# A change to a kernel

A Trainium2 kernel in raw Bass. Each change is traced through the code before it is run; then its result is given, and at the end why.

## The inputs

From the reference program:

~~~python
D_MODEL = 1024
BATCH = 1
SEQ = 1024
DEPTH = 1
D_MIX = D_MODEL
A_GROUPS = 8
A_GROUP_DIM = 64
A_WIDTH = A_GROUPS * A_GROUP_DIM
A_CONV = 3
DN_HEADS = 4
DN_HEAD_DIM = 128
DN_WIDTH = DN_HEADS * DN_HEAD_DIM
DN_CONV = 4
CHUNK = 64
D_FF = 2816
FF_CONV = 3
P_IN = 3 * A_WIDTH + 4 * DN_WIDTH + 2 * DN_HEADS
N_MOD = 6
EPS = 1e-6
kernel_name = "hybrid_shortconv_gdn_convffn_adaln"
_drawn_inputs = setup_inputs
def setup_inputs(seed: int = 0) -> dict:
    key = jax.random.key(seed)
    ks = jax.random.split(key, 20)
    f32 = jnp.float32
    def nrm(k, shape, s):
        return jax.random.normal(k, shape, f32) * s
    def gain(k, shape):
        return 1.0 + 0.02 * jax.random.normal(k, shape, f32)
    dt = jnp.exp(jax.random.uniform(ks[10], (DEPTH, DN_HEADS), f32, math.log(1e-3), math.log(1e-1)))
    return {
        'x': nrm(ks[0], (BATCH, SEQ, D_MODEL), 1.0),
        'c': nrm(ks[1], (BATCH, D_MODEL), 1.0),
        'ada_w': nrm(ks[2], (DEPTH, D_MODEL, N_MOD * D_MODEL), 0.5 * D_MODEL ** -0.5),
        'ada_b': nrm(ks[3], (DEPTH, N_MOD * D_MODEL), 0.02),
        'norm1_w': gain(ks[4], (DEPTH, D_MODEL)),
        'w_in': nrm(ks[5], (DEPTH, D_MODEL, P_IN), D_MODEL ** -0.5),
        'conv_a_w': nrm(ks[6], (DEPTH, A_CONV, A_WIDTH), A_CONV ** -0.5),
        'norm_a_w': gain(ks[7], (DEPTH, A_WIDTH)),
        'conv_qkv_w': nrm(ks[8], (DEPTH, DN_CONV, 3 * DN_WIDTH), DN_CONV ** -0.5),
        'a_log': jnp.log(jax.random.uniform(ks[9], (DEPTH, DN_HEADS), f32, 1.0, 16.0)),
        'dt_bias': dt + jnp.log(-jnp.expm1(-dt)),
        'norm_dn_w': gain(ks[11], (DEPTH, DN_HEAD_DIM)),
        'w_out': nrm(ks[12], (DEPTH, D_MIX, D_MODEL), D_MIX ** -0.5),
        'norm2_w': gain(ks[13], (DEPTH, D_MODEL)),
        'w_up': nrm(ks[14], (DEPTH, D_MODEL, 2 * D_FF), D_MODEL ** -0.5),
        'conv_ff_w': nrm(ks[15], (DEPTH, FF_CONV, 2 * D_FF), FF_CONV ** -0.5),
        'w_down': nrm(ks[16], (DEPTH, D_FF, D_MODEL), D_FF ** -0.5),
        'norm_f_w': gain(ks[17], (D_MODEL,)),
    }
def setup_inputs(seed=0):
    import zlib
    import numpy as np
    out = dict(_drawn_inputs(seed))
    spreads = {}
    factors = {'norm1_w': 6.676,
     'norm_a_w': 8.0,
     'a_log': 3.026,
     'norm_dn_w': 8.0,
     'norm2_w': 8.0,
     'norm_f_w': 2.887}
    for name, (base, spread) in spreads.items():
        noise = np.random.default_rng([zlib.crc32(name.encode()), seed]).standard_normal(out[name].shape)
        drawn = base * np.exp(spread * noise) if base else spread * noise
        out[name] = __import__('jax').numpy.asarray(drawn.astype(out[name].dtype))
    for name, factor in factors.items():
        out[name] = (out[name] * factor).astype(out[name].dtype)
    return out
~~~

## The kernel

This version passes the check below. Parts that the changes do not touch are left out, as marked.

~~~python
import math
from contextlib import ExitStack
import concourse.bass as bass
from concourse import mybir
F32 = mybir.dt.float32
F32R = mybir.dt.float32r
ALU = mybir.AluOpType
ACT = mybir.ActivationFunctionType
AX_X = mybir.AxisListType.X
P = 128
KIB = 1024
BANK = 512
def ds(start, n):
    return bass.ds(start, n)
def build_program(nc, x, c, ada_w, ada_b, norm1_w, w_in, conv_a_w, norm_a_w, conv_qkv_w, a_log,
                  dt_bias, norm_dn_w, w_out, norm2_w, w_up, conv_ff_w, w_down, norm_f_w, out):
    L, D = x.shape[1], x.shape[2]
# ... lines 18 to 20 left out
    NH = a_log.shape[1]
    KT = D // P
    TT = L // P
# ... lines 24 to 28 left out
    LEVELS = 7
    assert (L, D, AT, NH, DNW) == (1024, 1024, 4, 4, NH * P) and FT % 2 == 0
    ctx = ExitStack()
    with ctx:
        base = 16512 + 64
        def sb(name, offset, shape, dt=F32):
            return nc.alloc_sbuf_tensor_at(name, [P] + shape, dt, offset=offset)
        o_h = base
        o_q, o_k, o_v, o_z = (base + (64 + 16 * n) * KIB for n in range(4))
        o_a = base + 128 * KIB
        o_w = base + 144 * KIB
# ... lines 40 to 47 left out
        def small(name, shape, dt=F32):
            n = 4 * math.prod(shape)
            t = sb(name, cursor[0], shape, dt)
            cursor[0] += (n + 31) // 32 * 32
            assert cursor[0] <= 229344, cursor
            return t
        ident = small("ident", [P])
        ones = small("ones", [P])
        causal = small("causal", [P])
        group_ones = small("group_ones", [P])
        level_mask = sb("level_mask", o_w + 52 * KIB, [LEVELS, P])
# ... lines 59 to 61 left out
        col_a = small("col_a", [NA_ROWS])
        col_b = small("col_b", [NB_ROWS])
        col_c = small("col_c", [NC_ROWS])
        mod = small("mod", [NMOD * KT])
        c_act = small("c_act", [KT])
        scale1 = small("scale1", [KT])
        scale2 = small("scale2", [KT])
        eps_col = small("eps_col", [1])
        one_col = small("one_col", [1])
        qscale_col = small("qscale_col", [1])
        neg_dn_w = small("neg_dn_w", [1])
        ss = small("ss", [TT])
        var = small("var", [TT])
        rstd = small("rstd", [TT])
        ba = small("ba", [TT, 2 * NH])
        w_ba = small("w_ba", [KT, 2 * NH])
        gate_rows = small("gate_rows", [2, NH])
# ... lines 79 to 86 stand in the diff
        rows_a = sb("rows_a", o_w + 24 * KIB, [P])
# ... lines 88 to 93 stand in the diff
        hf = sb("hf", o_w + 36 * KIB, [KT, BANK])
        WSLOTS = 3
        w_split = sb("w_split", o_w, [WSLOTS, 2, KT, P], F32R)
        w_raw = sb("w_raw", o_w + 24 * KIB, [WSLOTS, KT, P])
# ... lines 98 to 103 stand in the diff
        kc = dn("kc", 0)
        gb_lt = dn("gb_lt", 1)
        egb = dn("egb", 2)
# ... lines 107 to 109 left out
        mlev = sb("mlev", o_w + 12 * KIB, [LEVELS - 1, NH, P])
# ... lines 111 to 119 left out
        osq = sb("osq", o_w + 52 * KIB, [L])
        wo_split = [sb("wo_split_a", o_w, [4, 2, D], F32R), None]
        wo_split_q = sb("wo_split_q", o_q, [2, 2, D], F32R)
        wo_split_z = sb("wo_split_z", o_z, [2, 2, D], F32R)
        wo_raw = sb("wo_raw", o_w + 32 * KIB, [3, D])
# ... lines 125 to 128 left out
        hf2 = sb("hf2", o_a + 8 * KIB, [2, KT, P])
        wg_split = sb("wg_split", o_w, [2, KT, P], F32R)
        wu_split = sb("wu_split", o_w + 8 * KIB, [2, KT, P], F32R)
        wd_split = sb("wd_split", o_w + 16 * KIB, [2, 2, D], F32R)
        act_split = sb("act_split", o_q, [2, 2, L], F32R)
        wg_raw = sb("wg_raw", o_w + 32 * KIB, [KT, P])
        wu_raw = sb("wu_raw", o_w + 36 * KIB, [KT, P])
        wd_raw = sb("wd_raw", o_w + 40 * KIB, [D])
        gate2_row = sb("gate2_row", o_w + 44 * KIB, [D])
        cg = sb("cg", o_z, [L])
        cu = sb("cu", o_z + 4 * KIB, [L])
        normf_row = sb("normf_row", o_z + 8 * KIB, [D])
        ps = ctx.enter_context(nc.psum_tensor("ps", [P, 8, BANK], F32))
        def bank(n, count=1, width=None):
            v = ps[:, n:n + count, :].rearrange("p b n -> p (b n)")
            return v if width is None else v.rearrange("p (q n) -> p q n", n=width)
        def sem(name):
            return ctx.enter_context(nc.semaphore(name))
        def sems(name, count):
            return [sem(f"{name}{n}") for n in range(count)]
# ... lines 149 to 163 stand in the diff
            ba_mm = sem("ba_mm")
            dn_over = sem("dn_over")
            wo_raw_in = sems("wo_raw_in", 3)
# ... lines 167 to 172 left out
            wd_lo = sem("wd_lo")
            normf_in = sem("normf_in")
            y_ready = sem("y_ready")
# ... lines 176 to 182 stand in the diff
            dn_kg = sem("dn_kg")
            dn_qd = sem("dn_qd")
            dn_lt = sem("dn_lt")
# ... lines 186 to 196 left out
            wd_gated = sem("wd_gated")
            wd_hi = sem("wd_hi")
            act_hi = sem("act_hi")
# ... lines 200 to 206 stand in the diff
            norm_hf = sem("norm_hf")
            gates_in = sem("gates_in")
            gate_act = sem("gate_act")
# ... lines 210 to 222 left out
            z_taken = sems("z_taken", 2)
# ... lines 224 to 255 left out
            up_tile_mm = sem("up_tile_mm")
            act_ready = sem("act_ready")
            x2_mlp = sem("x2_mlp")
# ... lines 259 to 266 stand in the diff
            dn_g_step = sem("dn_g_step")
            dn_d_step = sem("dn_d_step")
# ... lines 269 to 300 left out
        N1, N2, NF = 0, TT, 2 * TT
        UNITS = 2 * KT
# ... lines 303 to 308 stand in the diff
            half = u // KT
            return store[:, half * TH:(half + 1) * TH, part, u % KT, :]
        def hf_unit(u):
            return hf[:, u % KT, :].rearrange("p (t n) -> p t n", n=P)
        AX, AC, AB, Q, K, V, Z = range(7)
        NPOS = 7
        W_BASE = [2 * AW, AW, 0, 3 * AW, 3 * AW + DNW, 3 * AW + 2 * DNW, 3 * AW + 3 * DNW]
# ... lines 316 to 322 stand in the diff
        def x_in(tt):
# ... lines 324 to 333 stand in the diff
            return (wo_split_q if k < 6 else wo_split_z)[:, k % 2, :, :]
        block = ctx.enter_context(nc.Block())
        @block.sync
        def _(sp):
# ... lines 338 to 344 stand in the diff
            sp.dma_start(rows_a[C_ADAB:C_ADAB + NMOD * KT, :], rows(ada_b)).then_inc(s.rows_in, 16)
            sp.dma_start(rows_a[C_NA:C_NA + AT, :], rows(norm_a_w)).then_inc(s.rows_in, 16)
# ... lines 347 to 350 left out
                         conv_qkv_w.rearrange("o t (r n) -> (o t r) n", n=P)).then_inc(s.rows_in, 16)
            sp.dma_start(rows_b[C_FF2:C_FF2 + 2 * FT, :],
# ... lines 353 to 361 stand in the diff
            sp.dma_start(w_ba[:, :, :], win_v[:, :, nba:nba + 2 * NH]).then_inc(s.w_ba_in, 16)
            sp.dma_start(gate_rows[:, 0, :], a_log.to_broadcast([P, NH])).then_inc(s.gate_rows_in, 16)
            sp.dma_start(gate_rows[:, 1, :], dt_bias.to_broadcast([P, NH])).then_inc(s.gate_rows_in, 16)
            def wait(sem, value):
                sp.wait_ge(sem, value)
                if not isinstance(value, int):
                    sp.sem_inc(s.sp_past_wait, 1)
            def load_w(pos, j):
                slot = W_SLOT[pos]
                columns = win_v[:, :, W_BASE[pos]:W_BASE[pos] + NH * P][:, :, ds(j * P, P)]
# ... lines 372 to 383 stand in the diff
            def projection_loads(j, last):
                for pos in range(1, NPOS):
                    load_w(pos, j)
                    for b in ADA_AFTER[pos - 1]:
# ... lines 388 to 399 stand in the diff
            sp.wait_ge(s.dn_over, 1)
            for k in range(3):
                sp.dma_start(wo_raw[:, k, :], wout_v[:, k, :]).then_inc(s.wo_raw_in[k], 16)
            for tt in range(0, TT, 2):
                sp.dma_start(x2[:, tt:tt + 2, :], x_pairs[:, tt:tt + 2, :]).then_inc(x_in(tt), 16)
# ... lines 405 to 430 left out
        def _(pool):
# ... lines 432 to 446 left out
            ov = ones[:, :].rearrange("p (a n) -> p a n", n=GROUP)
# ... lines 448 to 453 left out
            for lev in range(LEVELS):
# ... lines 455 to 463 left out
            def split_lo(w, hi, lo, wait, n, done):
                pool.wait_ge(wait, n)
                pool.tensor_tensor(lo, w, hi.bitcast(F32), ALU.subtract).then_inc(done, 1)
# ... lines 467 to 479 stand in the diff
                proj_round(j, False)
            proj_round(NH - 1, True)
            def dn_part(n, slot):
# ... lines 483 to 486 left out
                pool.tensor_tensor(kg[:, slot, :, :], kc[:, :, :], egb[:, :, :], ALU.mult).then_inc(s.dn_kg, 1)
                pool.tensor_tensor(qd[:, slot, :, :], q_t[:, :, ds(n * P, P)], egb[:, :, :],
                                   ALU.mult).then_inc(s.dn_qd, 1)
                pool.wait_ge(s.dn_lt, n + 1)
                if not (isinstance(n, int) and n == 0):
                    pool.wait_ge(s.dn_p, n * (LEVELS - 1))
                for lev in range(1, LEVELS):
                    pool.tensor_tensor(mlev[:, lev - 1, :, :], gb_lt[:, :, :],
                                       level_mask[:, lev:lev + 1, :].to_broadcast([P, NH, P]),
                                       ALU.mult).then_inc(s.dn_m, 1)
# ... lines 497 to 509 left out
            def wo_tile(k):
# ... lines 511 to 513 left out
                pool.tensor_tensor(wo_raw[:, k % 3, :], wo_raw[:, k % 3, :], gate_row[:, :],
                                   ALU.mult).then_inc(s.wo_gated, 1)
# ... lines 516 to 529 left out
            def down_tile(f, slot):
                pool.wait_ge(s.wd_raw_in, 16 * (f + 1))
                pool.wait_ge(s.gate_row_ready, 2)
                pool.tensor_tensor(wd_raw[:, :], wd_raw[:, :], gate2_row[:, :], ALU.mult).then_inc(s.wd_gated, 1)
# ... lines 534 to 543 left out
            def mlp_pair(i, last):
                for u in range(2):
                    f = 2 * i + u
                    more = not (last and u == 1)
# ... lines 548 to 557 left out
        def _(act):
            def wait(sem, value):
                act.wait_ge(sem, value)
                if not isinstance(value, int):
                    act.sem_inc(s.act_past_wait, 1)
            def proj_hi(pos, j, free=None):
                slot = W_SLOT[pos]
# ... lines 565 to 571 stand in the diff
            def root(pair):
                wait(s.norm_inv, N1 + 2 * pair + 2)
                act.activation(rstd[:, 2 * pair:2 * pair + 2], var[:, 2 * pair:2 * pair + 2],
                               ACT.Sqrt).then_inc(s.norm_rstd, 2)
            for tt in range(TT):
                wait(x_in(tt), 16)
# ... lines 578 to 584 left out
            for u in range(UNITS):
                wait(s.norm_hf, u + 1)
                act.activation(unit(h, 0, u), hf_unit(u), ACT.Copy).then_inc(s.norm_hi, 1)
            wait(s.gates_in, 1)
            act.activation(tmp_g[:, :, :], tmp_g[:, :, :], ACT.Exp).then_inc(s.gate_act, 1)
            act.activation(beta[:, :, :], ba[:, :, 0:NH], ACT.Exp, scale=-1.0).then_inc(s.gate_act, 1)
# ... lines 591 to 593 left out
            act.activation(tmp_g[:, :, :], tmp_g[:, :, :], ACT.Ln, bias=one_col[:, 0:1]).then_inc(s.gate_act, 1)
            def tap(dst, src, weights, col, done):
                act.activation(dst, src, ACT.Copy, scale=weights[:, ds(col, 1)]).then_inc(done, 1)
# ... lines 597 to 606 left out
            def proj_round(j, last):
                proj_hi(AC, j, j * NPOS)
                wait(s.tile_mm, j * NPOS + 1)
                act.activation(flat(a_t, j), bank(T_BANK[AX], 2), ACT.Copy).then_inc(s.ax_taken, 1)
# ... lines 611 to 650 left out
            def dn_alone_start(n, slot):
# ... lines 652 to 659 left out
                act.activation(gb_lt[:, :, :], g[:, ds(n, 1), :].rearrange("p a h -> p (a h)").unsqueeze(2)
                               .to_broadcast([P, NH, P]), ACT.Copy).then_inc(s.dn_gb, 1)
                act.activation(kc[:, :, :], k_t[:, :, ds(n * P, P)], ACT.Copy).then_inc(s.dn_kc, 1)
# ... lines 663 to 671 left out
            def dn_first_t(n):
                wait(s.dn_t1, n + 1)
                act.activation(tm[:, :, :], bank(4, 1, P), ACT.Copy).then_inc(s.dn_t1_copied, 1)
            def dn_level(n, lev):
                wait(s.dn_p, n * (LEVELS - 1) + lev)
                act.activation(pm[:, :, :], bank(1, 1, P), ACT.Copy).then_inc(s.dn_pm, 1)
            def dn_vc(n):
# ... lines 679 to 682 left out
                act.activation(vc[:, :, :], v_t[:, :, ds(n * P, P)], ACT.Copy).then_inc(s.dn_vc, 1)
            def dn_rr(n):
                wait(s.dn_r, n + 1)
                act.activation(rr[:, :, :], bank(5, 1, P), ACT.Copy).then_inc(s.dn_rr, 1)
            def dn_o(n):
                wait(s.dn_o, n + 1)
                act.activation(q_t[:, :, ds(n * P, P)], bank(7, 1, P), ACT.Copy).then_inc(s.dn_o_copied, 1)
            def dn_step(n, slot, alone, dep):
# ... lines 691 to 700 left out
                if dep:
                    dn_o(n - 1)
                if alone:
# ... lines 704 to 712 stand in the diff
                dn_step(2 * i + 1, 1, True, True)
                act.activation(h[:, :, 0, ds(i, 1), :].rearrange("p t a n -> p (a t) n"),
                               a_t[:, ds(i, 1), :].rearrange("p a (t n) -> p (a t) n", n=P),
                               ACT.Copy).then_inc(s.ya_hi, 1)
                dn_step(2 * i + 2, 0, True, True)
            dn_step(TT - 1, 1, True, True)
            act.activation(h[:, :, 0, AT - 1, :], a_t[:, AT - 1, :].rearrange("p (t n) -> p t n", n=P),
                           ACT.Copy).then_inc(s.ya_hi, 1)
            dn_step(TT, 0, False, True)
            def wo_hi_part(k):
                wait(s.wo_gated, k + 1)
                act.activation(wo_part(k)[:, 0, :], wo_raw[:, k % 3, :], ACT.Copy).then_inc(s.wo_hi, 1)
            wait(s.gate_mm, 1)
            act.activation(gate_row[:, :], bank(2, 2), ACT.Copy).then_inc(s.gate_row_ready, 1)
            wait(s.dn_o_copied, TT)
            for hd in range(NH):
# ... lines 729 to 737 left out
                act.activation(h[:, :, 0, AT + hd, :], q_t[:, hd, :].rearrange("p (t n) -> p t n", n=P),
                               ACT.Copy).then_inc(s.yb_hi, 1)
# ... lines 740 to 744 left out
            act.activation(wg_split[:, 0, :, :], wg_raw[:, :, :], ACT.Copy).then_inc(s.wg_hi, 1)
            wait(s.wu_raw_in, 16)
            act.activation(wu_split[:, 0, :, :], wu_raw[:, :, :], ACT.Copy).then_inc(s.wu_hi, 1)
# ... lines 748 to 763 left out
            def mlp_pair(i, first, last):
                for u in range(2):
# ... lines 766 to 777 left out
                    act.activation(wd_split[:, u, 0, :], wd_raw[:, :], ACT.Copy).then_inc(s.wd_hi, 1)
                    wait(s.up_tile_mm, f + 1)
                    tap(cu[:, :], bank(2, 2), col_b, C_FF2 + FT + f, s.ff_tapped)
                    if more:
                        wait(s.wu_raw_in, 16 * (f + 2))
                        act.activation(wu_split[:, 0, :, :], wu_raw[:, :, :], ACT.Copy).then_inc(s.wu_hi, 1)
                    wait(s.act_ready, f + 1)
                    act.activation(act_split[:, u, 0, :], cg[:, :], ACT.Copy).then_inc(s.act_hi, 1)
# ... lines 786 to 798 left out
        def _(dve):
# ... lines 800 to 803 left out
            def inverse_ms(tt, count, tiles=1):
                cols = slice(tt, tt + tiles)
                dve.wait_ge(s.norm_ss, count)
                dve.tensor_scalar(var[:, cols], ss[:, cols], 1.0 / D, EPS, ALU.mult,
                                  ALU.add).then_inc(s.norm_ms, tiles)
                dve.wait_ge(s.norm_ms, count)
                dve.reciprocal(var[:, cols], var[:, cols]).then_inc(s.norm_inv, tiles)
            def norm1_rows(pair):
                dve.wait_ge(s.norm_rstd, N1 + 2 * pair + 2)
                for tt in (2 * pair, 2 * pair + 1):
                    dve.tensor_scalar(x_rows(tt), x_rows(tt), rstd[:, tt:tt + 1], None,
                                      ALU.mult).then_inc(s.norm_xn, 1)
            for pair in range(TT // 2):
                inverse_ms(2 * pair, N1 + 2 * pair + 2, 2)
# ... lines 818 to 823 stand in the diff
            dve.wait_ge(s.mod_step, 1)
            dve.scalar_tensor_tensor(out=scale1[:, :], in0=mod[:, SC1:SC1 + KT], scalar=1.0,
                                     in1=col_a[:, C_N1:C_N1 + KT], op0=ALU.add,
                                     op1=ALU.mult).then_inc(s.mod_step, 1)
            dve.wait_ge(s.mod_step, 2)
            for u in range(UNITS + 2):
# ... lines 830 to 837 stand in the diff
                        dve.wait_ge(s.norm_lo if u % 2 == 0 else s.norm_lo_odd, (u - KT) // 2 + 1)
                    dve.tensor_scalar(hf[:, k, :], bank(2 + u % TURN_BANKS), scale1[:, k:k + 1],
                                      mod[:, SH1 + k:SH1 + k + 1], ALU.mult, ALU.add).then_inc(s.norm_hf, 1)
                if u >= 2 and u % 2:
                    v = u - 2
# ... lines 843 to 850 stand in the diff
            dve.tensor_tensor(ba[:, :, NH:2 * NH], ba[:, :, NH:2 * NH],
                              gate_rows[:, 1:2, :].to_broadcast([P, TT, NH]), ALU.add).then_inc(s.gate_step, 1)
            dve.wait_ge(s.gate_step, 2)
            dve.tensor_scalar(tmp_m[:, :, :], ba[:, :, NH:2 * NH], 0.0, None, ALU.max).then_inc(s.gate_step, 1)
            dve.scalar_tensor_tensor(out=tmp_g[:, :, :], in0=ba[:, :, NH:2 * NH], scalar=-1.0,
                                     in1=ba[:, :, NH:2 * NH], op0=ALU.mult, op1=ALU.min).then_inc(s.gates_in, 1)
            dve.wait_ge(s.gate_act, 4)
            dve.tensor_scalar(beta[:, :, :], beta[:, :, :], 1.0, None, ALU.add).then_inc(s.gate_step, 1)
            dve.tensor_tensor(tmp_g[:, :, :], tmp_g[:, :, :], tmp_m[:, :, :], ALU.add).then_inc(s.gate_step, 1)
# ... lines 860 to 862 left out
            dve.scalar_tensor_tensor(out=g[:, :, :], in0=tmp_g[:, :, :], scalar=-1.0,
                                     in1=gate_rows[:, 0:1, :].to_broadcast([P, TT, NH]), op0=ALU.mult,
                                     op1=ALU.mult).then_inc(s.gate_step, 1)
            dve.wait_ge(s.gate_step, 6)
            dve.tensor_scalar(neg_dn_w[:, :], col_a[:, C_DN:C_DN + 1], -1.0, None, ALU.mult).then_inc(s.gate_step, 1)
            dve.wait_ge(s.gate_step, 7)
            dve.tensor_scalar(neg_beta[:, :, :], beta[:, :, :], -1.0, None, ALU.mult).then_inc(s.gates_ready, 1)
            def flat(store, j):
                return store[:, ds(j, 1), :].rearrange("p a n -> p (a n)")
            def conv_tap(dst, src, weight, lag, done):
                dve.scalar_tensor_tensor(out=dst[:, lag:L], in0=src[:, 0:L - lag], scalar=weight,
                                         in1=dst[:, lag:L], op0=ALU.mult, op1=ALU.add).then_inc(done, 1)
# ... lines 875 to 883 left out
            def proj_round(j):
                dve.wait_ge(s.ax_taken, j + 1)
                dve.wait_ge(s.tile_mm, j * NPOS + 2)
                dve.tensor_tensor(cx[:, :], bank(T_BANK[AC], 2), flat(a_t, j), ALU.mult).then_inc(s.cx_ready, 1)
# ... lines 888 to 892 left out
                dve.wait_ge(s.tile_mm, j * NPOS + 3)
                dve.tensor_tensor(flat(a_t, j), bank(T_BANK[AB], 2), flat(a_t, j), ALU.mult).then_inc(s.ya_raw, 1)
                conv4(j, flat(q_t, j), bank(T_BANK[Q], 2), 0)
                dve.wait_ge(s.stat_rs, 3 * j + 1)
                dve.scalar_tensor_tensor(out=flat(a_t, j), in0=flat(a_t, j), scalar=col_a[:, ds(C_NA + j, 1)],
                                         in1=sq[:, :], op0=ALU.mult, op1=ALU.mult).then_inc(s.ya_norm, 1)
                conv4(j, flat(k_t, j), bank(T_BANK[K], 2), 1)
                dve.wait_ge(s.stat_rs, 3 * j + 2)
                dve.tensor_tensor(flat(q_t, j), flat(q_t, j), sq[:, :], ALU.mult).then_inc(s.q_norm, 1)
# ... lines 902 to 908 stand in the diff
                proj_round(j)
            dve.wait_ge(s.mod_taken, NH)
            dve.scalar_tensor_tensor(out=scale2[:, :], in0=mod[:, SC2:SC2 + KT], scalar=1.0,
                                     in1=col_a[:, C_N2:C_N2 + KT], op0=ALU.add,
                                     op1=ALU.mult).then_inc(s.mod_step, 1)
            def by_head(t):
                return t.unsqueeze(2).to_broadcast([P, NH, P])
            def chunk_cols(t, n):
                return t[:, ds(n, 1), :].rearrange("p a h -> p (a h)")
            def all_heads(t):
                return t[:, :].unsqueeze(1).to_broadcast([P, NH, P])
            def dn_alone_start(n, slot):
                dve.wait_ge(s.dn_egb, n + 1)
                if not (isinstance(n, int) and n == 0):
                    dve.wait_ge(s.dn_t2, n * (LEVELS - 1))
                dve.tensor_tensor(pm[:, :, :], bank(0, 1, P), all_heads(ident), ALU.mult).then_inc(s.dn_g_step, 1)
                dve.wait_ge(s.dn_g_step, 2 * n + 1)
                dve.tensor_reduce(gc[:, :], pm[:, :, :], AX_X, ALU.add).then_inc(s.dn_g_step, 1)
# ... lines 927 to 933 left out
                dve.tensor_tensor(dec[:, :, :], dec[:, :, :], all_heads(causal), ALU.mult).then_inc(s.dn_masked, 1)
# ... lines 935 to 938 left out
                dve.tensor_tensor(gb_lt[:, :, :], bank(1, 1, P), dec[:, :, :], ALU.mult).then_inc(s.dn_l_step, 1)
                dve.tensor_tensor(att[:, slot, :, :], bank(2, 1, P), dec[:, :, :], ALU.mult).then_inc(s.dn_att, 1)
                dve.wait_ge(s.dn_l_step, n + 1)
                dve.tensor_tensor(gb_lt[:, :, :], gb_lt[:, :, :], by_head(chunk_cols(beta, n)), ALU.mult).then_inc(s.dn_lt, 1)
                dve.wait_ge(s.dn_lt, n + 1)
                dve.tensor_tensor(pm[:, :, :], gb_lt[:, :, :],
                                  level_mask[:, 0:1, :].to_broadcast([P, NH, P]), ALU.mult).then_inc(s.dn_t0, 1)
# ... lines 946 to 948 left out
                dve.tensor_tensor(um[:, slot, :, :], all_heads(ident), pm[:, :, :], ALU.subtract).then_inc(s.dn_u, 1)
# ... lines 950 to 1005 left out
            def drain_out(n):
                tt, half = n % (2 * TT) // 2, n % 2
# ... lines 1008 to 1049 left out
            def drain_down(i):
                for n in range(2 * TT):
                    tt, half = n // 2, n % 2
# ... lines 1053 to 1055 left out
            def mlp_pair(i, first):
                for u in range(2):
# ... lines 1058 to 1064 left out
                    dve.tensor_tensor(cg[:, :], cg[:, :], cu[:, :], ALU.mult).then_inc(s.act_ready, 1)
# ... lines 1066 to 1068 left out
            def final_rows(tt):
# ... lines 1070 to 1072 left out
                dve.scalar_tensor_tensor(out=x2[:, tt, :], in0=x2[:, tt, :], scalar=rstd[:, tt:tt + 1],
                                         in1=normf_row[:, :], op0=ALU.mult, op1=ALU.mult).then_inc(s.y_ready, 1)
            i = FT // 2 - 1
            for n in range(2 * TT):
                tt, half = n // 2, n % 2
                dve.wait_ge(s.down_tile_mm, i * 2 * TT + n + 1)
                piece = x2[:, tt, half * BANK:(half + 1) * BANK]
                dve.tensor_tensor(piece, piece, bank(4 + n % 4), ALU.add).then_inc(s.x2_mlp, 1)
# ... lines 1081 to 1084 left out
        def _(pe):
            def three_pass(dst, pairs):
                last = None
                for n, (a_hi, a_lo, b_hi, b_lo) in enumerate(pairs):
                    pe.matmul(dst, a_hi, b_hi, start=(n == 0), stop=False)
                    pe.matmul(dst, a_hi, b_lo, start=False, stop=False)
                    last = pe.matmul(dst, a_lo, b_hi, start=False, stop=(n == len(pairs) - 1))
                return last
            def h_half(part, k, half):
                return h[:, half * (TT // 2):(half + 1) * (TT // 2), part, k, :]
            pe.wait_ge(s.consts_ready, 1)
            pe.wait_ge(s.rows_in, 160)
            pe.transpose(bank(0)[:, 0:NA_ROWS], rows_a[0:NA_ROWS, :], ident[0:NA_ROWS, 0:NA_ROWS])
            pe.transpose(bank(0)[:, P:P + NB_ROWS], rows_b[0:NB_ROWS, :], ident[0:NB_ROWS, 0:NB_ROWS])
            pe.transpose(bank(0)[:, 2 * P:2 * P + NC_ROWS], rows_c[0:NC_ROWS, :],
                         ident[0:NC_ROWS, 0:NC_ROWS]).then_inc(s.rows_turned, 1)
            def turn1(u):
                half, k = u // KT, u % KT
                if k == 0:
                    pe.wait_ge(s.norm_xn, N1 + (half + 1) * TH)
                if u >= TURN_BANKS:
                    pe.wait_ge(s.norm_hf, u - TURN_BANKS + 1)
                for i in range(TH):
# ... lines 1108 to 1137 stand in the diff
                    pe.wait_ge(s.norm_step, tt - 1)
                for k in range(KT):
                    mm = pe.transpose(bank(4 + 2 * (tt % 2), 2, P)[:, k, :],
                                      xn2[:, tt % 2, k * P:(k + 1) * P], ident[:, :])
# ... lines 1142 to 1148 stand in the diff
                                    [(w_split[:, slot, 0, k, :], w_split[:, slot, 1, k, :],
                                      h_half(0, k, half), h_half(1, k, half)) for k in range(KT)])
                mm.then_inc(s.tile_mm, 1)
            def statistic(n, weights):
                pe.wait_ge(s.sq_ready, n + 1)
                pe.wait_ge(s.stat_ln, n)
                for half in range(2):
# ... lines 1156 to 1190 stand in the diff
                proj_round(j)
            def heads(dst, a, b, done=None, n=1):
                for hd in range(NH):
                    mm = pe.matmul(dst[:, hd, :], a[:, hd, :], b[:, hd, :], start=True, stop=True)
                if done is not None:
                    mm.then_inc(done, n)
            def dn_alone_start(n):
# ... lines 1198 to 1202 left out
                for hd in range(NH):
                    mm = pe.matmul(bank(0, 1, P)[:, hd, :], gb_lt[:, hd, :], causal[:, :], start=True, stop=True)
                mm.then_inc(s.dn_cum, 1)
                pe.wait_ge(s.dn_kc, n + 1)
                pe.wait_ge(s.dn_u, n * LEVELS)
# ... lines 1208 to 1211 left out
                for hd in range(NH):
                    mm = pe.transpose(bank(3, 1, P)[:, hd, :], kc[:, hd, :], ident[:, :])
                mm.then_inc(s.dn_kt, 1)
            def dn_first_t(n, slot):
                pe.wait_ge(s.dn_u, n * LEVELS + 1)
                if not (isinstance(n, int) and n == 0):
                    pe.wait_ge(s.dn_t1_copied, n)
                for hd in range(NH):
                    mm = pe.transpose(bank(4, 1, P)[:, hd, :], um[:, slot, hd, :], ident[:, :])
                mm.then_inc(s.dn_t1, 1)
            def dn_level(n, slot, lev):
                pe.wait_ge(s.dn_m, n * (LEVELS - 1) + lev)
# ... lines 1224 to 1227 left out
                else:
                    pe.wait_ge(s.dn_tm, n * (LEVELS - 2) + lev - 1)
                heads(bank(1, 1, P), mlev[:, lev - 1, :, :], tm, s.dn_p)
                pe.wait_ge(s.dn_pm, n * (LEVELS - 1) + lev)
                pe.wait_ge(s.dn_u, n * LEVELS + lev)
# ... lines 1233 to 1235 left out
            def dn_r(n, slot):
# ... lines 1237 to 1239 left out
                for hd in range(NH):
                    pe.matmul(bank(5, 1, P)[:, hd, :], vc[:, hd, :], ident[:, :], start=True, stop=False)
                    mm = pe.matmul(bank(5, 1, P)[:, hd, :], kg[:, slot, hd, :], st[:, hd, :], start=False, stop=True)
# ... lines 1243 to 1248 left out
            def dn_o_s(n, slot):
# ... lines 1250 to 1253 left out
                for hd in range(NH):
                    pe.matmul(bank(7, 1, P)[:, hd, :], st[:, hd, :], qd[:, slot, hd, :], start=True, stop=False)
                    mm = pe.matmul(bank(7, 1, P)[:, hd, :], vn[:, hd, :], att[:, slot, hd, :], start=False, stop=True)
# ... lines 1257 to 1282 left out
            def gate_row_mm(n):
                pe.wait_ge(s.diag_ready, KT * n)
                for half in range(2):
                    mm = pe.matmul(bank(2 + half), ones[:, :],
                                   diag[:, half * 4:half * 4 + 4, :], start=True, stop=True)
                mm.then_inc(s.gate_mm, 1)
            def out_tile(n):
                group, tt, half = n // (2 * TT), n % (2 * TT) // 2, n % 2
# ... lines 1291 to 1299 left out
                cols = slice(half * BANK, (half + 1) * BANK)
                mm = three_pass(dst, [(h[:, tt, 0, k, :], h[:, tt, 1, k, :], wo_part(k)[:, 0, cols],
# ... lines 1302 to 1305 left out
            def out_stat(hd):
                pe.wait_ge(s.osq_ready, hd + 1)
                pe.wait_ge(s.ostat_ln, hd)
                for half in range(2):
                    mm = pe.matmul(bank(4 + half), ones[:, :], osq[:, half * BANK:(half + 1) * BANK],
# ... lines 1311 to 1326 left out
            def wide_tile(w, first_bank, frees, mm_done, chunks=None):
                for half in range(2):
                    for sem, value in frees[half]:
                        pe.wait_ge(sem, value)
                    mm = three_pass(bank(first_bank + half),
# ... lines 1332 to 1334 left out
            def down(i):
                pe.wait_ge(s.act_lo, 2 * i + 2)
                pe.wait_ge(s.wd_lo, 2 * i + 2)
                for n in range(2 * TT):
                    tt, half = n // 2, n % 2
# ... lines 1340 to 1346 left out
                    cols = slice(half * BANK, (half + 1) * BANK)
                    mm = three_pass(bank(4 + n % 4),
# ... lines 1349 to 1392 left out
~~~

## The check

Each version is built for the chip and then run in the instruction-level simulator with its race detector on. The run must end, and the outputs must be finite and agree with the reference within bounds. A version can fail by a data race, a semaphore race, a deadlock, NaN or inf, wrong values, a read of memory that it has not written, or a refusal by the build. The simulator fills memory that was never written with NaN and refuses most reads of bytes that still belong to an earlier tile.

## Change 1, to the kernel above

~~~diff
--- before.py
+++ after.py
@@ -79,8 +79,8 @@
         g = small("g", [TT, NH])
         beta = small("beta", [TT, NH])
         neg_beta = small("neg_beta", [TT, NH])
-        tmp_g = small("tmp_g", [TT, NH])
-        tmp_m = small("tmp_m", [TT, NH])
+        tmp_g = sb("tmp_g", o_w + 52 * KIB + 4 * LEVELS * P, [TT, NH])
+        tmp_m = sb("tmp_m", o_w + 52 * KIB + 4 * LEVELS * P + 128, [TT, NH])
         gc = small("gc", [NH])
         kdec = small("kdec", [NH])
         cdec = small("cdec", [2, NH])
@@ -88,6 +88,7 @@
         rows_b = sb("rows_b", o_w + 24 * KIB + 512, [P])
         rows_c = sb("rows_c", o_w + 24 * KIB + 1024, [P])
         ada_first = [sb(f"ada_first{n}", o, [KT, BANK]) for n, o in enumerate((o_q, o_k, o_v, o_a))]
+        ba_rows = sb("ba_rows", o_q + 8 * KIB, [L])
         x_lo4 = sb("x_lo4", o_z, [4, D])
         x_hi4 = sb("x_hi4", o_w + 8 * KIB, [4, D])
         squares = sb("squares", o_w + 36 * KIB, [2, D])
@@ -98,6 +99,7 @@
         cx = sb("cx", o_w + 36 * KIB, [L])
         sq = sb("sq", o_w + 40 * KIB, [L])
         ada_raw = sb("ada_raw", o_w + 44 * KIB, [2, KT, P])
+        ada_sum = small("ada_sum", [6, P])
         def dn(name, n, slots=None):
             shape = [NH, P] if slots is None else [slots, NH, P]
             return sb(name, o_w + 2 * n * KIB, shape)
@@ -149,15 +151,15 @@
         class s:
             x_in = sems("x_in", 4)
             w_raw_in = sems("w_raw_in", 3)
-            w_hi_done = sems("w_hi_done", 3)
-            w_lo_done = sems("w_lo_done", 3)
             rows_in = sem("rows_in")
             ada_first_in = sems("ada_first_in", 4)
             w_ba_in = sem("w_ba_in")
             gate_rows_in = sem("gate_rows_in")
             sp_past_wait = sem("sp_past_wait")
             cols_ready = sem("cols_ready")
+            w_lo_done = sem("w_lo_done")
             ada_mm = sem("ada_mm")
+            ada_summed = sem("ada_summed")
             ada_in = sems("ada_in", 2)
             norm_lo = sem("norm_lo")
             norm_lo_odd = sem("norm_lo_odd")
@@ -176,7 +178,11 @@
             out_done = sem("out_done")
             const_built = sem("const_built")
             consts_ready = sem("consts_ready")
+            w_hi_done = sem("w_hi_done")
+            c_act_ready = sem("c_act_ready")
+            ada_first_step = sem("ada_first_step")
             norm_hi = sem("norm_hi")
+            ada_step = sem("ada_step")
             dn_r = sem("dn_r")
             dn_o = sem("dn_o")
             dn_egb = sem("dn_egb")
@@ -200,7 +206,6 @@
             act_lo = sem("act_lo")
             act_past_wait = sem("act_past_wait")
             tile_mm = sem("tile_mm")
-            c_act_ready = sem("c_act_ready")
             norm_inv = sem("norm_inv")
             norm_rstd = sem("norm_rstd")
             norm_ss = sem("norm_ss")
@@ -259,8 +264,11 @@
             rows_turned = sem("rows_turned")
             norm_ms = sem("norm_ms")
             norm_xn = sem("norm_xn")
+            ada_acc = sem("ada_acc")
             ada_first_mm = sem("ada_first_mm")
             mod_step = sem("mod_step")
+            ba_rows_ready = sem("ba_rows_ready")
+            ba_turned = sem("ba_turned")
             gate_step = sem("gate_step")
             mod_taken = sem("mod_taken")
             dn_t2 = sem("dn_t2")
@@ -303,6 +311,8 @@
         TH = TT // 2
         M2, LO2 = UNITS, UNITS // 2
         TURN_BANKS = 5
+        BA_BANK = [7, 0]
+        BA_COL = 2 * P
         def x_rows(tt):
             return x_lo4[:, tt, :] if tt < TH else x_hi4[:, tt - TH, :]
         def unit(store, part, u):
@@ -316,7 +326,9 @@
         W_SLOT = [0, 1, 2, 0, 1, 2, 1]
         USES = [W_SLOT.count(n) for n in range(WSLOTS)]
         T_BANK = [0, 2, 0, 2, 0, 2, 0]
-        ADA_AFTER = {AX: [0], AC: [1], AB: [2], Q: [3], K: [4], V: [5], Z: [6, 7]}
+        ADA_AFTER = {AX: [0], AC: [1], AB: [2], Q: [3], K: [4, 5], V: [6, 7]}
+        def ada_columns_of(b):
+            return ada_sum[:, b, :] if b < 6 else ada_raw[:, b % 2, 0, :]
         def use(pos, j):
             slot = W_SLOT[pos]
             return j * USES[slot] + W_SLOT[:pos].count(slot) + 1
@@ -324,10 +336,14 @@
             return s.x_in[tt // 2]
         def raw_in(slot):
             return s.w_raw_in[slot]
-        def hi_done(slot):
-            return s.w_hi_done[slot]
-        def lo_done(slot):
-            return s.w_lo_done[slot]
+        def nth(pos, j):
+            return j * NPOS + pos + 1
+        def slot_free(pos, j):
+            before = [p for p in range(pos) if W_SLOT[p] == W_SLOT[pos]]
+            if before:
+                return nth(before[-1], j)
+            last = max(p for p in range(NPOS) if W_SLOT[p] == W_SLOT[pos])
+            return nth(last, j) - NPOS if pos == AX else j * NPOS
         def wo_part(k):
             if k < 4:
                 return wo_split[0][:, k, :, :]
@@ -338,7 +354,6 @@
             def load_x(n):
                 sp.dma_start(x_lo4[:, 2 * n:2 * n + 2, :] if n < 2 else x_hi4[:, 2 * n - 4:2 * n - 2, :],
                              x_pairs[:, 2 * n:2 * n + 2, :]).then_inc(x_in(2 * n), 16)
-            load_x(0)
             sp.dma_start(rows_a[0:KT, :], rows(c)).then_inc(s.rows_in, 16)
             sp.dma_start(rows_a[C_N1:C_N1 + KT, :], rows(norm1_w)).then_inc(s.rows_in, 16)
             sp.dma_start(rows_a[C_N2:C_N2 + KT, :], rows(norm2_w)).then_inc(s.rows_in, 16)
@@ -353,9 +368,10 @@
                          conv_ff_w[:, 2, :].rearrange("o (r n) -> (o r) n", n=P)).then_inc(s.rows_in, 16)
             sp.dma_start(rows_c[0:NC_ROWS, :],
                          conv_ff_w[:, 0:2, :].rearrange("o t (r n) -> (o t r) n", n=P)).then_inc(s.rows_in, 16)
-            for n in range(1, TT // 2):
+            for n in range(TT // 2):
                 load_x(n)
             for n in range(4):
+                sp.wait_ge(s.x_in[n], 16)
                 sp.dma_start(ada_first[n][:, :, :], ada_v[:, :, n * BANK:(n + 1) * BANK]
                              ).then_inc(s.ada_first_in[n], 16)
             nba = 3 * AW + 4 * DNW
@@ -372,12 +388,15 @@
                 if pos == AX and isinstance(j, int) and j == 0:
                     sp.wait_ge(s.cols_ready, 3)
                 else:
-                    wait(lo_done(slot), use(pos, j) - 1)
+                    wait(s.w_lo_done, slot_free(pos, j))
                 sp.dma_start(w_raw[:, slot, :, :],
                              columns).then_inc(raw_in(slot), 16)
             def load_ada(b, j):
                 first = GT1 * P + (j * 8 + b) * P
-                wait(s.ada_mm, j * 8 + max(b - 1, 0))
+                if b < 2:
+                    wait(s.ada_mm, j)
+                else:
+                    wait(s.ada_summed, j * 8 + b - 1)
                 sp.dma_start(ada_raw[:, b % 2, :, :],
                              ada_v[:, :, ds(first, P)]).then_inc(
                                  s.ada_in[b % 2], 16)
@@ -388,12 +407,10 @@
                         load_ada(b, j)
                 if not last:
                     load_w(AX, j + 1)
-                for b in ADA_AFTER[Z]:
-                    load_ada(b, j)
             load_w(AX, 0)
             sp.wait_ge(s.norm_lo, LO2)
             sp.wait_ge(s.norm_lo_odd, UNITS // 2)
-            sp.wait_ge(s.ba_mm, TT)
+            sp.wait_ge(s.ba_mm, UNITS)
             with sp.Fori(0, NH - 1) as j:
                 projection_loads(j, False)
             projection_loads(NH - 1, True)
@@ -467,13 +484,37 @@
             def proj_lo(pos, j):
                 slot = W_SLOT[pos]
                 split_lo(w_raw[:, slot, :, :], w_split[:, slot, 0, :, :], w_split[:, slot, 1, :, :],
-                         hi_done(slot), use(pos, j), lo_done(slot))
+                         s.w_hi_done, nth(pos, j), s.w_lo_done)
             proj_lo(AX, 0)
+            pool.wait_ge(s.c_act_ready, 1)
+            pool.wait_ge(s.ada_first_in[0], 16)
+            a = ada_first[0]
+            pool.tensor_tensor(a[:, :, :], a[:, :, :], c_act[:, :].unsqueeze(2).to_broadcast([P, KT, BANK]),
+                               ALU.mult).then_inc(s.ada_first_step, 1)
+            for n, width in enumerate((4, 2, 1)):
+                pool.wait_ge(s.ada_first_step, n + 1)
+                pool.tensor_tensor(a[:, 0:width, :], a[:, 0:width, :], a[:, width:2 * width, :],
+                                   ALU.add).then_inc(s.ada_first_step, 1)
             for u in range(0, UNITS, 2):
                 split_lo(hf_unit(u), unit(h, 0, u), unit(h, 1, u), s.norm_hi, u + 1, s.norm_lo)
+            def ada_block(b, j):
+                a, done = ada_raw[:, b % 2, :, :], (j * 8 + b) * 3
+                pool.wait_ge(s.ada_in[b % 2], 16 * (4 * j + b // 2 + 1))
+                pool.tensor_tensor(a, a, c_act[:, :].unsqueeze(2).to_broadcast([P, KT, P]),
+                                   ALU.mult).then_inc(s.ada_step, 1)
+                pool.wait_ge(s.ada_step, done + 1)
+                pool.tensor_tensor(a[:, 0:4, :], a[:, 0:4, :], a[:, 4:8, :], ALU.add).then_inc(s.ada_step, 1)
+                pool.wait_ge(s.ada_step, done + 2)
+                pool.tensor_tensor(a[:, 0:2, :], a[:, 0:2, :], a[:, 2:4, :], ALU.add).then_inc(s.ada_step, 1)
+                pool.wait_ge(s.ada_step, done + 3)
+                if b == 0:
+                    pool.wait_ge(s.ada_mm, j)
+                pool.tensor_tensor(ada_columns_of(b), a[:, 0, :], a[:, 1, :], ALU.add).then_inc(s.ada_summed, 1)
             def proj_round(j, last):
                 for pos in range(1, NPOS):
                     proj_lo(pos, j)
+                    for b in ADA_AFTER[pos - 1]:
+                        ada_block(b, j)
                 if not last:
                     proj_lo(AX, j + 1)
             with pool.Fori(0, NH - 1) as j:
@@ -565,7 +606,7 @@
                 wait(raw_in(slot), 16 * use(pos, j))
                 if free is not None:
                     wait(s.tile_mm, free)
-                act.activation(w_split[:, slot, 0, :, :], w_raw[:, slot, :, :], ACT.Copy).then_inc(hi_done(slot), 1)
+                act.activation(w_split[:, slot, 0, :, :], w_raw[:, slot, :, :], ACT.Copy).then_inc(s.w_hi_done, 1)
             wait(s.cols_ready, 1)
             act.activation(c_act[:, :], col_a[:, C_C:C_C + KT], ACT.Silu).then_inc(s.c_act_ready, 1)
             proj_hi(AX, 0)
@@ -704,9 +745,8 @@
                     for lev in range(3, LEVELS):
                         dn_level(n, lev)
             wait(s.tile_mm, NH * NPOS)
-            wait(s.ada_mm, NH * 8)
-            for slot in range(WSLOTS):
-                wait(lo_done(slot), NH * USES[slot])
+            wait(s.ada_mm, NH)
+            wait(s.w_lo_done, NH * NPOS)
             dn_vc(0)
             dn_step(0, 0, True, False)
             with act.Fori(0, TT // 2 - 1) as i:
@@ -818,6 +858,15 @@
                 if pair:
                     norm1_rows(pair - 1)
             norm1_rows(TT // 2 - 1)
+            dve.wait_ge(s.c_act_ready, 1)
+            for n in range(2, 4):
+                a = ada_first[n]
+                dve.wait_ge(s.ada_first_in[n], 16)
+                dve.tensor_scalar(a[:, 0, :], a[:, 0, :], c_act[:, 0:1], None, ALU.mult).then_inc(s.ada_acc, 1)
+                for k in range(1, KT):
+                    dve.wait_ge(s.ada_acc, (n - 2) * KT + k)
+                    dve.scalar_tensor_tensor(out=a[:, 0, :], in0=a[:, k, :], scalar=c_act[:, k:k + 1],
+                                             in1=a[:, 0, :], op0=ALU.mult, op1=ALU.add).then_inc(s.ada_acc, 1)
             dve.wait_ge(s.ada_first_mm, 1)
             dve.tensor_tensor(mod[:, 0:2 * KT], bank(1)[:, 0:2 * KT],
                               col_a[:, C_ADAB:C_ADAB + 2 * KT], ALU.add).then_inc(s.mod_step, 1)
@@ -830,8 +879,8 @@
                 k = u % KT
                 if u < UNITS:
                     dve.wait_ge(s.norm_turned, u + 1)
-                    if u == KT:
-                        dve.wait_ge(s.ba_mm, TH)
+                    if u >= KT:
+                        dve.wait_ge(s.ba_mm, u - KT + 1)
                     if u == 0:
                         dve.wait_ge(s.norm_ss, N1 + TT)
                     elif u >= KT:
@@ -843,8 +892,12 @@
                     dve.wait_ge(s.norm_hi, v + 1)
                     dve.tensor_tensor(unit(h, 1, v), hf_unit(v), unit(h, 0, v).bitcast(F32),
                                       ALU.subtract).then_inc(s.norm_lo_odd, 1)
-            dve.wait_ge(s.ba_mm, TT)
-            dve.tensor_copy(ba[:, :, :], bank(7)[:, 0:TT * 2 * NH].rearrange("p (t n) -> p t n", n=2 * NH)
+            for half in range(2):
+                dve.wait_ge(s.ba_mm, (half + 1) * KT)
+                dve.tensor_copy(ba_rows[0:2 * NH, half * BANK:(half + 1) * BANK],
+                                bank(BA_BANK[half])[0:2 * NH, :]).then_inc(s.ba_rows_ready, 1)
+            dve.wait_ge(s.ba_turned, 1)
+            dve.tensor_copy(ba[:, :, :], bank(1)[:, BA_COL:BA_COL + TT * 2 * NH].rearrange("p (t n) -> p t n", n=2 * NH)
                             ).then_inc(s.gate_step, 1)
             dve.wait_ge(s.gate_step, 1)
             dve.wait_ge(s.gate_rows_in, 32)
@@ -902,7 +955,7 @@
                 conv4(j, flat(v_t, j), bank(T_BANK[V], 2), 2)
                 dve.wait_ge(s.stat_rs, 3 * j + 3)
                 dve.tensor_tensor(flat(k_t, j), flat(k_t, j), sq[:, :], ALU.mult).then_inc(s.k_norm, 1)
-                dve.wait_ge(s.ada_mm, 8 * j + 8)
+                dve.wait_ge(s.ada_mm, j + 1)
                 dve.tensor_tensor(mod[:, ds(GT1 + j * 8, 8)], bank(6)[:, 0:8],
                                   col_a[:, ds(C_ADAB + GT1 + j * 8, 8)], ALU.add).then_inc(s.mod_taken, 1)
             with dve.Fori(0, NH) as j:
@@ -1108,30 +1161,37 @@
                     mm = pe.transpose(bank(2 + u % TURN_BANKS)[:, i * P:(i + 1) * P],
                                       x_rows(half * TH + i)[:, k * P:(k + 1) * P], ident[:, :])
                 mm.then_inc(s.norm_turned, 1)
-            def beta_alpha(half):
-                pe.wait_ge(s.norm_hf, (half + 1) * KT)
-                for i in range(TH):
-                    tt = half * TH + i
-                    for k in range(KT):
-                        mm = pe.matmul(bank(7)[:, tt * 2 * NH:(tt + 1) * 2 * NH], hf[:, k, i * P:(i + 1) * P],
-                                       w_ba[:, k, :], start=(k == 0), stop=(k == KT - 1))
-                    mm.then_inc(s.ba_mm, 1)
+            def beta_alpha(u):
+                half, k = u // KT, u % KT
+                pe.wait_ge(s.norm_hf, u + 1)
+                pe.matmul(bank(BA_BANK[half])[0:2 * NH, :], w_ba[:, k, :], hf[:, k, :],
+                          start=(k == 0), stop=(k == KT - 1)).then_inc(s.ba_mm, 1)
             for u in range(TURN_BANKS):
                 turn1(u)
             pe.wait_ge(s.c_act_ready, 1)
-            for blk in range(2 * KT):
-                pe.wait_ge(s.ada_first_in[blk // 4], 16)
-                for k in range(KT):
-                    mm = pe.matmul(bank(1)[:, blk:blk + 1], ada_first[blk // 4][:, k, blk % 4 * P:(blk % 4 + 1) * P],
-                                   c_act[:, k:k + 1], start=(k == 0), stop=(k == KT - 1))
+            for blk in [4, 5, 6, 7, 0, 1, 2, 3, 8, 9, 10, 11, 12, 13, 14, 15]:
+                n, cols = blk // 4, slice(blk % 4 * P, (blk % 4 + 1) * P)
+                if n == 0:
+                    pe.wait_ge(s.ada_first_step, 4)
+                elif n == 1:
+                    pe.wait_ge(s.ada_first_in[1], 16)
+                else:
+                    pe.wait_ge(s.ada_acc, (n - 1) * KT)
+                for k in range(KT if n == 1 else 1):
+                    mm = pe.matmul(bank(1)[:, blk:blk + 1], ada_first[n][:, k, cols],
+                                   c_act[:, k:k + 1] if n == 1 else ones[:, 0:1],
+                                   start=(k == 0), stop=(n != 1 or k == KT - 1))
             mm.then_inc(s.ada_first_mm, 1)
-            for u in range(TURN_BANKS, KT + TURN_BANKS):
-                turn1(u)
             pe.wait_ge(s.w_ba_in, 16)
-            beta_alpha(0)
-            for u in range(KT + TURN_BANKS, UNITS):
-                turn1(u)
-            beta_alpha(1)
+            for u in range(UNITS):
+                if u + TURN_BANKS < UNITS:
+                    turn1(u + TURN_BANKS)
+                beta_alpha(u)
+            pe.wait_ge(s.ba_rows_ready, 2)
+            for tt in range(TT):
+                mm = pe.transpose(bank(1)[:, BA_COL + tt * 2 * NH:BA_COL + (tt + 1) * 2 * NH],
+                                  ba_rows[0:2 * NH, tt * P:(tt + 1) * P], ident[0:2 * NH, 0:2 * NH])
+            mm.then_inc(s.ba_turned, 1)
             def turn2(tt):
                 pe.wait_ge(s.norm_xn, N2 + tt + 1)
                 if tt >= 2:
@@ -1142,7 +1202,7 @@
                 mm.then_inc(s.norm_turned, 1)
             def proj_tile(pos, j, free):
                 slot = W_SLOT[pos]
-                pe.wait_ge(lo_done(slot), use(pos, j))
+                pe.wait_ge(s.w_lo_done, nth(pos, j))
                 for half in range(2):
                     pe.wait_ge(*free[half])
                     mm = three_pass(bank(T_BANK[pos] + half),
@@ -1156,35 +1216,24 @@
                     mm = pe.matmul(bank(4 + half), weights[:, :], sq[:, half * BANK:(half + 1) * BANK],
                                    start=True, stop=True)
                 mm.then_inc(s.stat_mm, 1)
-            def ada_block(b, j):
-                pe.wait_ge(s.ada_in[b % 2], 16 * (4 * j + b // 2 + 1))
-                if b == 0:
-                    pe.wait_ge(s.mod_taken, j)
-                for k in range(KT):
-                    mm = pe.matmul(bank(6)[:, b:b + 1], ada_raw[:, b % 2, k, :], c_act[:, k:k + 1],
-                                   start=(k == 0), stop=(k == KT - 1))
+            def ada_columns(j):
+                pe.wait_ge(s.ada_summed, 8 * (j + 1))
+                pe.wait_ge(s.mod_taken, j)
+                for b in range(8):
+                    mm = pe.matmul(bank(6)[:, b:b + 1], ada_columns_of(b), ones[:, 0:1], start=True, stop=True)
                 mm.then_inc(s.ada_mm, 1)
             def proj_round(j):
-                def ada(pos):
-                    for b in ADA_AFTER[pos]:
-                        ada_block(b, j)
                 proj_tile(AX, j, [(s.z_taken[0], j), (s.z_taken[1], j)])
-                ada(AX)
                 proj_tile(AC, j, [(s.conv_step, 11 * j)] * 2)
-                ada(AC)
                 proj_tile(AB, j, [(s.ax_taken, j + 1)] * 2)
-                ada(AB)
                 proj_tile(Q, j, [(s.cx_ready, j + 1)] * 2)
                 statistic(3 * j, group_ones)
-                ada(Q)
                 proj_tile(K, j, [(s.ya_raw, j + 1)] * 2)
                 statistic(3 * j + 1, ones)
-                ada(K)
                 proj_tile(V, j, [(s.conv_step, 11 * j + 5)] * 2)
                 statistic(3 * j + 2, ones)
-                ada(V)
                 proj_tile(Z, j, [(s.conv_step, 11 * j + 8)] * 2)
-                ada(Z)
+                ada_columns(j)
             pe.wait_ge(s.norm_lo, LO2)
             pe.wait_ge(s.norm_lo_odd, UNITS // 2)
             with pe.Fori(0, NH) as j:
~~~

### Trace

1. The diff, hunk by hunk.
 - `tmp_g` and `tmp_m` move to `o_w + 52 KIB + 3584` and `+ 3712`.
 - `ba_rows` is new at `o_q + 8 KIB`, 4 KiB. `ada_sum` is new from `small`, 6*128*4 = 3072 bytes.
 - Semaphores: the per-slot `w_hi_done` and `w_lo_done` become one each. `ada_summed`, `ada_first_step`, `ada_step`, `ada_acc`, `ba_rows_ready` and `ba_turned` are new.
 - `BA_BANK`, `BA_COL`, `ADA_AFTER`, `nth` and `slot_free` are new or altered.
 - SP: x loads move after the rows, `ada_first` loads wait on `x_in`, `load_w` and `load_ada` have new waits, and `ba_mm` is awaited at `UNITS`.
 - Pool: tree sum of `ada_first[0]`, and an `ada_block` for each block.
 - ACT: `w_hi_done`, and the final waits before the delta part.
 - DVE: accumulates `ada_first[2]` and `[3]`, copies banks 7 and 0 into `ba_rows`, then copies bank 1 into `ba`; `ada_mm` is awaited at j + 1.
 - PE: shorter first modulation, `beta_alpha(u)`, eight transposes into bank 1, and `ada_columns`.

2. Space. The start of `cursor` is left out; the natural start is `o_w + 56 KIB` = 16576 + 147456 + 57344 = 221376. Four 512-byte constants make 2048. The row counts are also left out; the loads suggest about 89, 92 and 88 rows, so 384 + 384 + 352 = 1120. `mod` 192, `c_act` and scales 96, four single columns 128, `ss/var/rstd` 96, `ba` and `w_ba` 512, `gate_rows` 32, `g/beta/neg_beta` 384, `gc/kdec/cdec` 96. The total is 4704, and 7776 with `ada_sum`: 229152 against 229344. On that estimate it fits.

3. Do the moved temporaries hit anything? `level_mask` takes 7*128*4 = 3584 bytes from `o_w + 52 KIB`, and `tmp_g` begins exactly at its end. `hf` and `ada_raw` end at 52 KiB. `osq` covers the place but belongs to the output phase. No printed overlap is live.

4. Weight slots. `W_SLOT = [0,1,2,0,1,2,1]`. In round 0, AC and AB wait for 0, Q for 1, K for 2, V for 3, Z for 5, and AX of round 1 for `nth(3,1) - 7` = 4. Each names the previous user of the slot. In round 2, AC waits for 14, which is Z of round 1; AB also waits for 14, stricter than the needed 13. The last Z waits for 26. Pool issues AX0, AC..Z, AX1, so `w_lo_done` counts in `nth` order. The middle of ACT's `proj_round` is left out; its printed part starts with AC, after `proj_hi(AX, 0)`.

5. Ada loads. b = 2 waits `ada_summed` ≥ 8j + 1, so block 0 has left slot 0; b = 7 waits 8j + 6, so block 5 has left slot 1. For j = 1, b = 0 waits `ada_mm` ≥ 1, after PE read the sum of block 6 in `ada_raw[:,0,0,:]`. The last round has the same form. Pool handles 4 and 5 after V's low part and 6 and 7 after Z's. Does SP stall in a cycle? Load 6 needs block 4, whose data and V's weights are already issued, and Z's weights are issued before load 6. No cycle.

6. Pool arithmetic in `ada_block`: three increments of `ada_step` per block, with waits at done + 1, + 2, + 3. The halving 8→4→2→1 is complete. Rewriting `ada_sum` is guarded by `if b == 0: pool.wait_ge(s.ada_mm, j)`. Each lane stays in its own partition and all operands are SBUF, legal for GpSimd. PE then waits `8 * (j + 1)` and `mod_taken` ≥ j before it writes bank 6.

7. First modulation. `ada_first_step` reaches 4 after waits at 1, 2, 3. `ada_acc` reaches 8 for n = 2 and 16 for n = 3; PE waits `(n - 1) * KT` = 8 and 16. The `ones` column completes the partition sum. For n = 1, all eight k use `c_act`. The starts and stops give one group per column.

8. `beta_alpha`. The shape is [8, 512] from `w_ba` [128, 8] and `hf` [128, 512]. PE at u = 0 runs `turn1(5)`, which needs `norm_hf` ≥ 1; DVE at u = 8 needs `ba_mm` ≥ 1; PE at u = 8 runs `turn1(13)`, needing `norm_hf` ≥ 9. There is no cycle. Turns use banks 2 to 6, so the open groups in banks 7 and 0 are left alone.

9. `ba_rows` overlaps k = 4, 5 of `ada_first[0]`. Pool finished with those before `ada_first_step` 4, PE waited for that, and DVE waited for `ada_first_mm`. The `ba_rows` bytes read by PE, partitions 0 to 7 and all 1024 columns, are written before `ba_rows_ready` 2. Closed.

10. Bank reuse at the end of this part. PE waits `ba_rows_ready` ≥ 2, so DVE's reads of banks 7 and 0 are over. It then writes eight transposes to `bank(1)[:, 256:320]` and increments `ba_turned`. DVE answers with `dve.wait_ge(s.ba_turned, 1)` and `dve.tensor_copy(ba[:, :, :], bank(1)[:, BA_COL:...])`, which increments `gate_step`. Does PE wait for this read before it reuses bank 1?

11. What PE does next: `pe.wait_ge(s.norm_lo, LO2)` and `pe.wait_ge(s.norm_lo_odd, UNITS // 2)`, both 8. `norm_lo` is Pool's. The eighth `norm_lo_odd` comes from DVE at u = 17, before the `ba_rows` copies in DVE order, so it says nothing about the later copy. Then `proj_tile(AX, 0, ...)` waits `w_lo_done` ≥ 1, Pool's early `proj_lo(AX, 0)`, and `z_taken[0]` and `z_taken[1]` ≥ 0, which hold at once. With `T_BANK[AX] = 0`, half 0 writes bank 0 and half 1 writes all 512 columns of bank 1.

12. Could another semaphore carry the order? `gate_step` is waited on only by DVE in the printed lines, and no PE wait up to that tile names it or `gates_in`. Half 0's 24 matmuls give the copy time, but a duration is not a wait. The earlier kernel kept this result in bank 7, which AX does not touch; the move to bank 1 created the conflict. The Trainium skill's page "PSUM — Partial Sum Buffer" says a TensorE write and a VectorE read of the same bank and quadrant must be guarded by a semaphore, with no arbitration in hardware. Here the very columns 256 to 319 are also overwritten.

13. The bank 0 half is safe through `ba_rows_ready`, and later rounds wait for `z_taken` j ≥ 1. Only the first AX tile is exposed. The last ACT waits, `ada_mm` 4 and `w_lo_done` 28, match the final counts.

14. Weighing. No deadlock, arithmetic error or unwritten read was found. The one fault is PE's AX half-1 write to bank 1, unordered with DVE's copy of the transposed beta and alpha. The missing edge exists on every schedule, so the forecast is that the race detector reports it even though the values would probably come out right.

Verdict before the run: it fails with a data race (chance of passing: 7 in 100).

### Result

The version failed with a data race.

~~~text
PsumBankConflict: PSUM bank conflict (core 0): PE WRITE(ps) and the earlier DVE READ(ps) both use PSUM bank 1, partitions 0-31, and nothing orders them: the earlier instruction is DVE instruction #64 and engine PE is only synchronized with DVE instructions through #63.
Prior Instruction I-2058 : DVE TensorCopy wait:S[ba_turned]>=1 out=[dt.float32@ba_74_set:[[64, 128], [1, 64]]] in=[dt.float32@ps_set+768:[[4096, 128], [1, 64]]]  update:S[gate_step]++1
Current Instruction I-3334 :  PE Matmult wait:S[z_taken1]>=R[PE_PE___fori_3298_i_snap_3301] out=[dt.float32@ps_set+512:[[4096, 128], [1, 512]]] in=[dt.float32r@h_49_set+8192:[[16384, 128], [2048, 4], [1, 128]], dt.float32r@w_split_97_set:[[6144, 128], [1, 128]]] start_tensor_calc=True stop_tensor_calc=False tile_size=(128, 128) tile_position=(0, 0) 
~~~

## Trying a fix

Steps 10 to 12 found this. DVE instruction #64 is the `ba` copy, reading from +768, bank 1 column 256; the PE write at +512 is AX half 1 in round 0. PE is ordered only through #63, likely the second `ba_rows` copy, so it needs `gate_step` ≥ 1.

~~~diff
--- before.py
+++ after.py
@@ -1237,4 +1237,5 @@
             pe.wait_ge(s.norm_lo, LO2)
             pe.wait_ge(s.norm_lo_odd, UNITS // 2)
+            pe.wait_ge(s.gate_step, 1)
             with pe.Fori(0, NH) as j:
                 proj_round(j)
~~~

The first `gate_step` increment belongs to the `ba` copy, so PE enters the projection loop only after that read of bank 1. DVE's next `gate_step` increment follows its own wait for 1, hence the uncounted increments race with nothing. The copy needs only `ba_turned`, which PE has already issued, so no cycle arises. No space is added. A later race in the new `ada` or weight chain, near left-out lines, could still be hidden. Chance of passing: 88 in 100.

The patched version passed the check.

The patched version passed; it was not run on a chip. The patch cures the fault with the missing wait. It gives up the overlap of AX half 0, in bank 0, with the `ba` copy; a wait just before half 1 would keep it, untested. The hidden race feared in the forecast did not appear.

## Why change 1 failed

The deciding rule is to guard PSUM by semaphore per bank and quadrant, here with a wait that covers the last read and not just an earlier one. It comes from the message and from the Trainium skill's page "PSUM — Partial Sum Buffer". Before the change the beta and alpha result stood in bank 7, which the AX tile does not write, so the same AX waits were enough.

A chip is exposed too: by that page an overlap raises an error and corrupts reads, and later AX data would replace beta and alpha. Whether the two meet in time is not run.

The trace in hindsight. The forecast before the run was right; steps 10 to 12 decided it. Step 2 rested on an estimate of the left-out `cursor` start and row counts; the failing build reached the simulator, and the patched version passed with the same `ada_sum`, which settles that the space fits. Step 4 left ACT's middle order unseen. The patched version keeps the slot, ada and `ba_rows` arrangements, so the doubts about them are settled for the simulator. The trace named no second fault, and the patched run showed none.

To carry over. When a change moves an intermediate result to another PSUM bank, find the next TensorE write to that bank and quadrant, and check that PE waits, directly or through a chain of waits on other engines, on a semaphore raised by the last read or by a compute instruction or a drain that the reader's engine issues after it; a wait on an earlier instruction of that engine does not cover the read.
